# A change to a kernel

A Trainium2 kernel in raw Bass. Each change is traced through the code before it is run; then its result is given, and at the end why.

## The inputs

From the reference program:

~~~python
D_MODEL = 1024
BATCH = 1
SEQ = 256
DEPTH = 1
MEM_LEN = 256
RMS_EPS = 1e-6
SB_HEADS = 16
SB_HEAD_DIM = 64
SB_WIDTH = SB_HEADS * SB_HEAD_DIM
SB_BLOCK = 128
SSM_EXPAND = 2
SSM_INNER = SSM_EXPAND * D_MODEL
SSM_HEAD_DIM = 64
SSM_HEADS = SSM_INNER // SSM_HEAD_DIM
SSM_GROUPS = 4
SSM_STATE = 128
SSM_CONV = 4
SSM_CHUNK = 128
SSM_CONV_DIM = SSM_INNER + 2 * SSM_GROUPS * SSM_STATE
XA_HEADS = 4
XA_HEAD_DIM = D_MODEL // XA_HEADS
FFN_HIDDEN = ((8 * D_MODEL + 767) // 768) * 256
IN_SIZES = (SB_WIDTH, SB_WIDTH, SB_WIDTH, SSM_INNER, SSM_CONV_DIM, SSM_HEADS, D_MODEL, D_MODEL)
IN_WIDTH = 3 * SB_WIDTH + SSM_INNER + SSM_CONV_DIM + SSM_HEADS + 2 * D_MODEL
DEPTH_2 = 2
N_MIXERS = 3
HEAD_DIM = 64
N_MIX_HEADS = 12
MIX_WIDTH = N_MIX_HEADS * HEAD_DIM
N_MEM_HEADS = 4
MEM_WIDTH = N_MEM_HEADS * HEAD_DIM
OUT_WIDTH = MIX_WIDTH + MEM_WIDTH
Q_BLOCK = 128
MLA_Q_RANK = 256
MLA_KV_RANK = 128
MLA_NOPE_DIM = 64
MLA_ROPE_DIM = 32
MLA_V_DIM = 64
ROPE_THETA = 10000.0
def setup_inputs(seed=0):
    out = dict(first_inputs(seed))
    for name, value in second_inputs(seed + 1).items():
        if name != "x":
            out[name + "_2"] = value
    return out
def setup_inputs(seed=0):
    import zlib
    import numpy as np
    out = dict(_drawn_inputs(seed))
    spreads = {}
    factors = {'conv_b': 5.692,
     'g_ssm_norm': 3.977,
     'g_post_mix': 3.158,
     'g_pre_xa': 4.147,
     'g_mem': 2.731,
     'g_post_xa': 3.94,
     'g_pre_ffn': 3.745,
     'g_post_ffn': 5.345,
     'norm_mix_2': 3.481,
     'mem_norm_2': 8.0,
     'mem_q_gain_2': 8.0,
     'mem_k_gain_2': 8.0,
     'fox_q_gain_2': 8.0,
     'fox_k_gain_2': 8.0,
     'mla_qa_norm_2': 8.0,
     'mla_kva_norm_2': 5.242,
     'mla_q_gain_2': 8.0,
     'mla_k_gain_2': 8.0,
     'ffn_conv_b_2': 8.0}
    for name, (base, spread) in spreads.items():
        noise = np.random.default_rng([zlib.crc32(name.encode()), seed]).standard_normal(out[name].shape)
        drawn = base * np.exp(spread * noise) if base else spread * noise
        out[name] = jnp.asarray(drawn.astype(out[name].dtype))
    for name, factor in factors.items():
        out[name] = (out[name] * factor).astype(out[name].dtype)
    return out
~~~

## The kernel

This version passes the check below. Parts that the changes do not touch are left out, as marked.

~~~python
from contextlib import ExitStack
import math
import concourse.bass as bass
from concourse import mybir
F32 = mybir.dt.float32
F32R = mybir.dt.float32r
I32 = mybir.dt.int32
ALU = mybir.AluOpType
ACT = mybir.ActivationFunctionType
AX = mybir.AxisListType.X
P = 128
SEQ = 256
MT = SEQ // P
D = 1024
KD = D // P
EPS = 1e-6
# ... lines 17 to 26 left out
FFN = 2816
FT = FFN // P
# ... lines 29 to 33 left out
HEADS, HD = 12, 64
MIX = HEADS * HD
MEM_HEADS = 4
# ... lines 37 to 42 left out
Q_RANK, KV_RANK, ROPE = 256, 128, 32
# ... lines 44 to 70 left out
    def at(self, *key):
        assert key not in self.counts, (self.name, key)
        self.n += 1
        self.counts[key] = self.n * self.unit
        return self.sem, self.unit
    def by(self, *key):
        return self.sem, self.unit if self.known is None else self.known[key]
# ... lines 78 to 91 left out
        self.X = [self.X_both[:, part, :, :] for part in range(2)]
# ... lines 93 to 96 left out
        self.res = self.sb("res", [P, MT, D])
        self.ident, self.ones, self.upto, self.beyond, self.neg_from, self.neg_ones, self.strict, self.causal = (
            self.sb(name, [P, P]) for name in ("ident", "ones", "upto", "beyond", "neg_from", "neg_ones", "strict", "causal"))
        self.half_neg = self.sb("half_neg", [P, 64])
        self.cols = self.sb("cols", [P, 5 * P])
# ... lines 102 to 105 left out
        self.parts = self.sb("norm_parts", [P, 20])
# ... lines 107 to 114 left out
        self.psum_a, self.psum_b, self.psum_c = (
            self.ctx.enter_context(nc.psum_tensor(n, [P, w], F32)) for n, w in (("psum_a", 1024), ("psum_b", 1024), ("psum_c", 2048)))
# ... lines 117 to 126 left out
        self.junk_rows = self.put("junk_rows", [P, MT, D], y_lo_at + half)
        at = self.top = -(-self.top // 128) * 128
# ... lines 129 to 144 left out
        self.gain = self.put("gain", [P, D], at + 32768)
# ... lines 146 to 151 left out
        self.hid = [self.put(n, [P, 2, SEQ], o, F32R) for n, o in (("ffn_hidden_hi", at), ("ffn_hidden_lo", at + 2048))]
# ... lines 153 to 156 left out
        self.both = self.put("ffn_both", [P, 2, 2, SEQ], at + 23040)
# ... lines 158 to 177 left out
        self.k_r = self.put("mla_k_r", [P, MT, ROPE], at + 2048)
# ... lines 179 to 185 left out
        self.mem_rstd = self.put("mla_mem_rstd", [P, MT, MEM_HEADS], at + 27104)
# ... lines 187 to 211 left out
        def halves(unit, mat, col, n=512, k0=0, first=0):
            for h in range(2):
                block((unit, first + h), mat, k0 + 4 * h, 4, col, n)
        def square(unit, mat, col=0):
# ... lines 216 to 267 left out
        for layer in range(2):
# ... lines 269 to 279 left out
        self.bank = {name: (self.psum_a, self.psum_b)[j % 2] for j, (name, _) in enumerate(UNITS)}
# ... lines 281 to 284 left out
        self.before = {name: UNITS[j - 2] for j, (name, _) in enumerate(UNITS) if j >= 2}
        del self.before["fmq"], self.before["fvf"]
        self.col_of, at = {}, 0
# ... lines 288 to 301 left out
        self.rounded, self.split, self.used = new("rounded"), new("split"), new("used")
# ... lines 303 to 309 left out
        self.part_made, self.norm_part, self.post_part = new("part_made"), new("norm_part"), new("post_part")
        self.res_added, self.post_sq_act, self.post_gain_dve, self.post_sums, self.post_mean, self.post_root = (
            new(n) for n in ("res_added", "post_sq_act", "post_gain_dve", "post_sums", "post_mean", "post_root"))
# ... lines 313 to 364 left out
    for p, (key, parts) in enumerate(k.pieces):
# ... lines 366 to 377 left out
def act_split(k, n=2):
    act = k.nc.scalar
    for p in range(k.act_split_at, min(k.act_split_at + n, len(k.pieces))):
        (key, parts), s = k.pieces[p], p % SLOTS
        size = parts[0][1] * parts[0][2]
        act.wait_ge(*k.arrived[s].by(*key, parts[-1][0]))
        if p >= SLOTS:
            act.wait_ge(*k.used.by(*k.pieces[p - SLOTS][0]))
        act.activation(k.w_hi[:, s, 0:size], k.raw[:, s, 0:size], ACT.Copy).then_inc(*k.rounded.at(*key))
    k.act_split_at += n
# ... lines 388 to 390 left out
        (key, parts), s = k.pieces[p], p % SLOTS
# ... lines 392 to 398 left out
    key, parts = k.pieces[k.dve_split_at]
    n = parts[0][1] * parts[0][2]
    at = slice(n * j // of, n * (j + 1) // of)
# ... lines 402 to 408 left out
    key, parts = k.pieces[p]
# ... lines 410 to 413 left out
    key, s, at = quarter_of(k, k.act_split_at, h)
# ... lines 415 to 420 left out
def dve_split_quarter(k, h, in_one=False):
    dve = k.nc.vector
    key, s, at = quarter_of(k, k.dve_split_at, h)
    dve.wait_ge(*(k.rounded.by(*key) if in_one else k.rounded_part.by(*key, h)))
    dve.tensor_tensor(k.w_lo[:, s, at], k.raw[:, s, at], k.w_hi[:, s, at].bitcast(F32), ALU.subtract).then_inc(
        *(k.split.at(*key) if h == QUARTERS - 1 else k.split_part.at(*key, h)))
    k.dve_split_at += h == QUARTERS - 1
def three(k, out_ap, l, r, start, stop):
    pe = k.nc.tensor
    pe.matmul(out_ap, l[0], r[0], start=start, stop=False, skip_group_check=True)
    pe.matmul(out_ap, l[0], r[1], start=False, stop=False, skip_group_check=True)
    return pe.matmul(out_ap, l[1], r[0], start=False, stop=stop, skip_group_check=True)
def piece_of(k, key, nk, n):
    s = k.place[key] % SLOTS
    return [w[:, s, 0:nk * n].rearrange("p (k n) -> p k n", n=n) for w in (k.w_hi, k.w_lo)]
def pe_bank(k, unit):
    pe = k.nc.tensor
    before, engines = k.before.get(unit, ("", ""))
# ... lines 439 to 443 left out
    pe, ps = k.nc.tensor, k.bank[unit]
# ... lines 445 to 457 left out
    pe, ps = k.nc.tensor, k.bank[unit]
# ... lines 459 to 471 left out
def pe_natural_half(k, ps, key, act_in, n, half, after=None):
# ... lines 473 to 476 left out
        kk = half * 4 + kt
# ... lines 478 to 486 left out
def act_copy_out(k, unit, dst, scale=1.0):
    act, ps = k.nc.scalar, k.bank[unit]
    act.wait_ge(*k.used.by(unit, 1))
    act.activation(dst, tiles_of(ps[:, 0:512], dst.shape[1]), ACT.Copy, scale=scale).then_inc(*k.out_act.at(unit))
def dve_copy_out(k, unit, dst, scale=1.0):
    dve, ps = k.nc.vector, k.bank[unit]
# ... lines 493 to 495 left out
    at = 8 + 4 * which
    k.nc.scalar.activation(k.junk_rows[:, 0, :], src[:, 0, :], ACT.Square, accum_out=k.squares[:, at:at + 1]).then_inc(*k.norm_sq_act.at(tag))
def dve_norm_sums(k, tag, src, which=0):
    dve, at = k.nc.vector, 8 + 4 * which
    dve.scalar_tensor_tensor(out=k.junk_rows[:, 1, :], in0=src[:, 1, :], scalar=1.0, in1=src[:, 1, :], op0=ALU.mult, op1=ALU.mult,
                             accum_out=k.squares[:, at + 1:at + 2]).then_inc(*k.norm_sq_dve.at(tag))
    sums = k.squares[:, at:at + 2]
# ... lines 503 to 506 left out
    pool, at = k.nc.gpsimd, 8 + 4 * which
# ... lines 508 to 510 left out
    dve, at = k.nc.vector, 8 + 4 * which
# ... lines 512 to 514 left out
    act, at = k.nc.scalar, 8 + 4 * which
    act.wait_ge(*k.norm_root.by(tag))
    act.activation(k.normed_rows[:, 0, :], src[:, 0, :], ACT.Copy, scale=k.squares[:, at + 2:at + 3]).then_inc(*k.scaled_act.at(tag))
def quarter(k, j):
    return k.psum_c[:, 512 * (j % 4):512 * (j % 4) + SEQ]
def pe_turn(k, tag, tiles=range(KD)):
# ... lines 521 to 525 left out
        ps = quarter(k, j)
# ... lines 527 to 534 left out
        ps = quarter(k, j)
# ... lines 536 to 539 left out
def act_turn(k, tag, dst, gain, kd=KD, k_to=0, quarters=False, split_after=None):
    act = k.nc.scalar
    for j in range(kd):
        act.wait_ge(*k.turned.by(tag, j))
        act.activation(dst[0][:, k_to + j, :], quarter(k, j), ACT.Copy,
                       scale=k.cols[:, gain + j:gain + j + 1]).then_inc(*k.hi_made.at(tag, j))
        if j == split_after:
            act_split(k, 1)
        if quarters and j < 2 * QUARTERS - 1:
            act_split_quarter(k, (j + 1) % QUARTERS)
def dve_turn(k, tag, dst, gain, kd=KD, k_to=0, quarters=False, splits={}):
    dve = k.nc.vector
    for j in range(kd):
        if quarters:
            dve_split_quarter(k, j % QUARTERS)
        dve.wait_ge(*k.hi_made.by(tag, j))
        dve.scalar_tensor_tensor(out=dst[1][:, k_to + j, :], in0=quarter(k, j), scalar=k.cols[:, gain + j:gain + j + 1],
                                 in1=dst[0][:, k_to + j, :].bitcast(F32), op0=ALU.mult, op1=ALU.subtract).then_inc(*k.lo_made.at(tag, j))
        if j in splits:
            dve_split_quarter(k, splits[j], True)
def part(c):
    return slice(512 * c, 512 * c + 512)
def act_norm_parts(k, tag, ready):
    for m, c in PARTS:
        k.nc.scalar.wait_ge(*ready(m, c))
        k.nc.scalar.activation(k.junk_rows[:, m, part(c)], k.res[:, m, part(c)], ACT.Square,
                               accum_out=k.parts[:, 2 * m + c:2 * m + c + 1]).then_inc(*k.norm_sq_act.at(tag, m, c))
def dve_norm_means(k, tag):
    dve, x = k.nc.vector, k.parts
    for m in range(MT):
        dve.wait_ge(*k.norm_sq_act.by(tag, m, 0))
        dve.tensor_scalar(x[:, 4 + m:5 + m], x[:, 2 * m:2 * m + 1], 1.0 / D, EPS, ALU.mult, ALU.add).then_inc(*k.norm_part.at(tag, m))
        dve.wait_ge(*k.norm_part.by(tag, m))
        dve.wait_ge(*k.norm_sq_act.by(tag, m, 1))
        dve.scalar_tensor_tensor(out=x[:, 6 + m:7 + m], in0=x[:, 2 * m + 1:2 * m + 2], scalar=1.0 / D, in1=x[:, 4 + m:5 + m], op0=ALU.mult,
                                 op1=ALU.add).then_inc(*k.norm_mean.at(tag, m))
def act_first_squares(k):
    act = k.nc.scalar
    for m in range(MT):
        act.wait_ge(*k.x_in[m, 0].by("x"))
        act.activation(k.junk_rows[:, m, part(0)], k.res[:, m, part(0)], ACT.Square,
                       accum_out=k.parts[:, 2 * m:2 * m + 1]).then_inc(*k.norm_sq_act.at("mix", m, 0))
def dve_first_norm(k):
    dve, x = k.nc.vector, k.parts
    def squares(m):
        rows = k.res[:, m, part(1)]
        dve.wait_ge(*k.x_in[m, 1].by("x"))
        dve.scalar_tensor_tensor(out=k.junk_rows[:, m, part(1)], in0=rows, scalar=1.0, in1=rows, op0=ALU.mult, op1=ALU.mult,
                                 accum_out=x[:, 2 * m + 1:2 * m + 2]).then_inc(*k.norm_sq_dve.at("mix", m))
# ... lines 589 to 605 left out
def pool_norm_roots(k, tag):
    pool = k.nc.gpsimd
    for m in range(MT):
        pool.wait_ge(*k.norm_mean.by(tag, m))
        pool.tensor_tensor(k.parts[:, 8 + m:9 + m], k.parts[:, 6 + m:7 + m], k.half_neg[:, 0:1], ALU.pow).then_inc(*k.norm_root.at(tag, m))
def dve_norm_second(k, tag):
    dve = k.nc.vector
    dve.wait_ge(*k.norm_root.by(tag, 1))
    for c in range(2):
        dve.tensor_scalar(k.normed_rows[:, 1, part(c)], k.res[:, 1, part(c)], k.parts[:, 9:10], None, ALU.mult).then_inc(
            *k.scaled_dve.at(tag, 1, c))
def act_norm_first(k, tag):
    act = k.nc.scalar
    act.wait_ge(*k.norm_root.by(tag, 0))
    for c in range(2):
        act.activation(k.normed_rows[:, 0, part(c)], k.res[:, 0, part(c)], ACT.Copy, scale=k.parts[:, 8:9]).then_inc(
            *k.scaled_act.at(tag, 0, c))
# ... lines 623 to 626 left out
def pe_warm(k, ps, n):
    for _ in range(n):
        k.nc.tensor.matmul(ps[:, 0:P], k.ident[:], k.ident[:], start=True, stop=True)
# ... lines 630 to 632 left out
        mm = pe.transpose(quarter(k, j)[:, m * P:(m + 1) * P], k.normed_rows[:, m, j * P:(j + 1) * P], k.ident[:])
        if m:
            mm.then_inc(*k.turned.at(tag, j))
def pe_turn_parts(k, tag):
    pe = k.nc.tensor
    pe.wait_ge(*k.scaled_act.by(tag, 0, 0))
    pe_turn_rows(k, tag, 0)
    pe.wait_ge(*k.scaled_dve.by(tag, 1, 0))
    pe_turn_rows(k, tag, 1)
def pe_turn_late(k, tag, kk):
    pe = k.nc.tensor
    if kk == 0:
        pe.wait_ge(*k.scaled_act.by(*((tag, 1, 1) if tag == "mix" else (tag, 0, 1))))
        if tag != "mix":
            pe.wait_ge(*k.scaled_dve.by(tag, 1, 1))
    for j in (4 + 2 * kk, 5 + 2 * kk):
        pe.wait_ge(*k.lo_made.by(tag, j - 4))
        for m in range(MT):
            mm = pe.transpose(quarter(k, j)[:, m * P:(m + 1) * P], k.normed_rows[:, m, j * P:(j + 1) * P], k.ident[:])
        mm.then_inc(*k.turned.at(tag, j))
def act_post_parts(k, tag, last):
    for m, c in PARTS:
        k.nc.scalar.wait_ge(*(k.part_made.by(tag, m, c) if (m, c) != (1, 1) else k.used.by(*last)))
        k.nc.scalar.activation(k.junk_rows[:, m, part(c)], k.psum_c[:, D * m + 512 * c:D * m + 512 * c + 512], ACT.Square,
                               accum_out=k.parts[:, 10 + 2 * m + c:11 + 2 * m + c]).then_inc(*k.post_sq_act.at(tag, m, c))
# ... lines 658 to 690 left out
def act_cross_post(k, m, c):
    act = k.nc.scalar
    act.wait_ge(*(k.part_made.by("xo", 0, 1) if (m, c) == (0, 1) else k.used.by(f"xo{c}", 1)))
    act.activation(k.junk_rows[:, m, part(c)], cross_bank(k, m, c), ACT.Square,
                   accum_out=k.parts[:, 10 + 2 * m + c:11 + 2 * m + c]).then_inc(*k.post_sq_act.at("xo", m, c))
# ... lines 696 to 727 left out
def dve_add_parts(k, key, last):
    dve = k.nc.vector
    for m, c in PARTS:
        dve.wait_ge(*(k.part_made.by(*key, m, c) if (m, c) != (1, 1) else k.used.by(*last)))
        r = k.res[:, m, part(c)]
        dve.tensor_tensor(r, k.psum_c[:, D * m + 512 * c:D * m + 512 * c + 512], r, ALU.add).then_inc(*k.res_added.at(*key, m, c))
# ... lines 734 to 738 left out
    act.activation(ps[1], ps[1], ACT.Square, accum_out=sums[1]).then_inc(*k.out_act.at(unit))
# ... lines 740 to 790 left out
        for at in range(0, P, ROPE):
# ... lines 792 to 815 left out
        mm = pe.transpose(ps[:, j * P:j * P + n], k.stage[0:n, j, :], k.ident[0:n, 0:n])
# ... lines 817 to 835 left out
        mm = pe.matmul(z[:, b, SEQ:384], k.k_t[r, j, P:SEQ], k.q_t[r, j, P:SEQ], start=False, stop=False, skip_group_check=True)
# ... lines 837 to 844 left out
        mm = pe.matmul(z[:, b, SEQ:384], k.neg_from[:], L[:, SEQ:384], start=False, stop=True, skip_group_check=True)
# ... lines 846 to 923 left out
    pe, ps = k.nc.tensor, k.bank["att0"]
# ... lines 925 to 985 left out
    act, ps = k.nc.scalar, k.bank[f"ga{c}"]
# ... lines 987 to 996 left out
    act, ps = k.nc.scalar, k.bank[unit]
# ... lines 998 to 1002 left out
    dve, ps = k.nc.vector, k.bank[unit]
# ... lines 1004 to 1014 left out
    pe, ps = k.nc.tensor, k.bank["dt"]
# ... lines 1016 to 1028 left out
        mm = pe.transpose(dt_turn_bank(k)[:, SSM_HEADS * m:SSM_HEADS * (m + 1)], dt_rows(k)[:, m * P:(m + 1) * P],
                          k.ident[0:SSM_HEADS, 0:SSM_HEADS])
# ... lines 1031 to 1041 left out
    dve, ps = k.nc.vector, k.bank["dt"]
# ... lines 1043 to 1060 left out
    at = k.col_of[name] + tap * (XBC // P) + j
    return k.cols[:, at:at + 1]
def act_conv_first(k, unit, u, tile):
    act, ps = k.nc.scalar, k.bank[unit]
    act.wait_ge(*k.used.by(unit, 1))
    for j in range(4):
        t = act.activation(k.conv[:, u, j, :], ps[:, j * SEQ:(j + 1) * SEQ], ACT.Identity,
                           scale=conv_col(k, "conv_w", 3, tile + j), bias=conv_col(k, "conv_b", 0, tile + j))
# ... lines 1069 to 1076 left out
    dve, ps = k.nc.vector, k.bank[unit]
# ... lines 1078 to 1132 left out
        ps = k.bank[unit]
# ... lines 1134 to 1177 left out
        mm = pe.matmul(cb[:, P * c:P * c + P], k.b_t[:, g, P * c:P * c + P], k.c_t[:, g, P * c:P * c + P], start=c == 0, stop=True,
                       skip_group_check=True)
# ... lines 1180 to 1278 left out
        at = 512 * c + (4 * q + h) * SSM_HD
        mm = pe.matmul(k.psum_c[:, at:at + SSM_HD], k.rows[:, g % 2, 2 * c + q, h, :], k.xc[:, g % 2, c, 4 * q + h, :],
                       start=q == 0 and h == 0, stop=True, skip_group_check=True)
# ... lines 1282 to 1428 left out
def act_z_squares(k, g):
# ... lines 1430 to 1433 left out
    for m in range(MT):
        act.activation(k.gated[:, u, m, :], k.y_n[:, m, g * GW:(g + 1) * GW], ACT.Square,
                       accum_out=k.small[:, 8 * u + m:8 * u + m + 1]).then_inc(*k.z_sq.at(g, m))
def dve_z_mean(k, g):
    dve, u = k.nc.vector, g % 2
    sums = k.small[:, 8 * u:8 * u + 2]
# ... lines 1440 to 1462 left out
    at = k.col_of["g_ssm_norm"] + g * 4 + j
# ... lines 1464 to 1468 left out
        (hi, _), src, gain = z_part(k, g, j)
        act.activation(hi, src, ACT.Copy, scale=gain).then_inc(*k.z_hi.at(g, j))
def dve_z_turn(k, g):
    dve = k.nc.vector
    for bank in range(2):
# ... lines 1474 to 1491 left out
def dve_ssm_merge(k, c):
# ... lines 1493 to 1495 left out
    for j in range(2):
        tiles = slice(4 * c + 2 * j, 4 * c + 2 * j + 2)
# ... lines 1498 to 1504 left out
def act_ssm_merge(k, c):
    act = k.nc.scalar
    for j in range(2):
        tiles = slice(4 * c + 2 * j, 4 * c + 2 * j + 2)
# ... lines 1509 to 1512 left out
    ang, kk, red, posf = (k.rot[:, j, :, :] for j in range(4))
# ... lines 1514 to 1528 left out
        for part in two_pi:
# ... lines 1530 to 1558 left out
def act_exp(k, i, b, prob, peak, total, causal):
    act, sc = k.nc.scalar, score_of(k, b)
    act.wait_ge(*k.peak_in.by(i, b))
    for m, (lo, hi) in enumerate(row_parts(causal)):
        act.activation(prob[:, b, lo:hi], sc[:, lo:hi], ACT.Exp, bias=peak[:, b, m:m + 1],
                       accum_out=total[:, b, m:m + 1]).then_inc(*k.exped.at(i, b, m))
# ... lines 1565 to 1600 left out
def pe_cross_scores(k, i):
# ... lines 1602 to 1605 left out
    for b in range(2):
        tiles = range(4 * i + 2 * b, 4 * i + 2 * b + 2)
# ... lines 1608 to 1695 left out
def dve_cross_out(k, i):
    dve, key = k.nc.vector, ("xa", i)
    for b in range(2):
        (hi, lo), o = cross_out(k, i, b)
        dve.wait_ge(*k.o_hi.by(key, b))
        dve.tensor_tensor(lo, o, hi.bitcast(F32), ALU.subtract).then_inc(*k.o_lo.at(key, b))
def ffn_ps(k, h):
    return (k.psum_a, k.psum_b)[h % 2]
def pe_gate_up_first(k, ps, w, after):
    pe = k.nc.tensor
    pe.wait_ge(*k.hi_made.by(after, 0))
# ... lines 1707 to 1710 left out
    pe.wait_ge(*k.lo_made.by(after, 0))
# ... lines 1712 to 1715 left out
def pe_gate_up(k, tag, h, after=None):
    pe, ps, key = k.nc.tensor, ffn_ps(k, h), (tag, "gu", h)
    pe.wait_ge(*k.split.by(*key))
    w = piece_of(k, key, KD, SEQ)
    if h >= 2:
        pe.wait_ge(*k.ffn_both.by(tag, h - 2, 1))
    if after:
        pe_gate_up_first(k, ps, w, after)
    for kt in range(1 if after else 0, KD):
        if after:
            pe.wait_ge(*k.lo_made.by(after, kt))
# ... lines 1727 to 1732 left out
        if after and kt == 1:
            pe_turn_late(k, after, 1)
    mm.then_inc(*k.used.at(*key))
def pe_down(k, tag, h):
    pe, u, key = k.nc.tensor, h % 2, (tag, "dn", h)
    pe.wait_ge(*k.split.by(*key))
    w = [x[:, 0, :] for x in piece_of(k, key, 1, D)]
    pe.wait_ge(*k.ffn_lo.by(tag, h))
    for m in range(MT):
        for n in range(2):
            mm = three(k, k.psum_c[:, D * m + 512 * n:D * m + 512 * n + 512], [x[:, u, m * P:(m + 1) * P] for x in k.hid],
                       [x[:, 512 * n:512 * n + 512] for x in w], h == 0, True)
# ... lines 1745 to 1750 stand in the diff
def act_hidden(k, tag, h, layer):
    act, u = k.nc.scalar, h % 2
    if h >= 2:
        act.wait_ge(*k.ffn_h.by(tag, h - 2))
    if layer is None:
        act.wait_ge(*k.ffn_both.by(tag, h, 0))
        act.activation(k.pre[:, u, 0, :], k.both[:, u, 0, :], ACT.Silu).then_inc(*k.ffn_pre.at(tag, h, 0))
        return
    for j in range(2):
        act.wait_ge(*k.ffn_both.by(tag, h, j))
        act.activation(k.pre[:, u, j, :], k.both[:, u, j, :], ACT.Identity, scale=ffn_col(k, "ffn_conv_w_2", layer, 2, j, h),
# ... lines 1762 to 1764 left out
def dve_hidden(k, tag, h, layer):
# ... lines 1766 to 1768 left out
    for j in range(2):
        dve.tensor_reduce(k.both[:, u, j, :], ps[:, 512 * j:512 * j + 512].rearrange("p (n t) -> p t n", n=2), AX,
                          ALU.add).then_inc(*k.ffn_both.at(tag, h, j))
# ... lines 1772 to 1774 left out
    if layer is None:
        dve.wait_ge(*k.ffn_both.by(tag, h, 1))
# ... lines 1777 to 1793 left out
    dve.tensor_tensor(k.hid[1][:, u, :], k.h32[:, u, :], k.hid[0][:, u, :].bitcast(F32), ALU.subtract).then_inc(*k.ffn_lo.at(tag, h))
def pool_hidden(k, tag, h):
    pool, u = k.nc.gpsimd, h % 2
    pool.wait_ge(*k.ffn_h.by(tag, h))
    if h >= 2:
        pool.wait_ge(*k.used.by(tag, "dn", h - 2))
    pool.tensor_copy(k.hid[0][:, u, :], k.h32[:, u, :]).then_inc(*k.ffn_hi.at(tag, h))
def pe_ffn(k, tag, norm):
    pe = k.nc.tensor
    pe_gate_up(k, tag, 0, norm)
    for h in range(1, FT):
        if tag == "ffn" and h == 6:
            pe.wait_ge(*k.k_mem_in.by())
        pe_gate_up(k, tag, h)
        if tag == "ffn" and h == 5:
            pe.wait_ge(*k.ffn_both.by(tag, 4, 1))
# ... lines 1810 to 1816 stand in the diff
    act.preload_act_table_set("silu_and_others")
    for h in range(FT):
        if layer is None and h == 2:
            act_memory_norm(k)
        act_split(k, 2 if h else 1)
# ... lines 1822 to 1824 left out
def dve_ffn(k, tag, layer):
# ... lines 1826 to 1828 left out
    for h in range(FT):
# ... lines 1830 to 1843 left out
def act_head_sums(k, key, squares, x):
    for m in range(MT):
        k.nc.scalar.activation(squares(m), x(m), ACT.Square).then_inc(*k.head_sq.at(key, m))
def dve_head_sums(k, key, sums, squares):
    dve = k.nc.vector
    for m in range(MT):
        dve.wait_ge(*k.head_sq.by(key, m))
        dve.tensor_reduce(sums[:, m, :], squares(m), AX, ALU.add).then_inc(*k.head_sum.at(key, m))
def dve_head_mean(k, key, sums, dim):
    k.nc.vector.tensor_scalar(sums, sums, 1.0 / dim, EPS, ALU.mult, ALU.add).then_inc(*k.head_mean.at(key))
def pool_head_root(k, key, sums):
    pool, n = k.nc.gpsimd, sums.shape[2]
    pool.wait_ge(*k.head_mean.by(key))
    pool.tensor_tensor(sums, sums, k.half_neg[:, 0:MT * n].rearrange("p (m h) -> p m h", m=MT), ALU.pow).then_inc(*k.head_root.at(key))
def dve_out(k, layer):
    dve = k.nc.vector
    for m, c in PARTS:
        dve.wait_ge(*(k.used.by("out", layer, c, 0) if m else k.part_made.by("out", layer, m, c)))
# ... lines 1862 to 1934 left out
def dve_fox_sums(k, unit):
    dve = k.nc.vector
    _, n, at = fox_rows(k, unit)
    sums = k.fox_rstd[:, :, at, 0:n // HD]
# ... lines 1939 to 1944 left out
def pool_fox_rows(k, unit):
    pool = k.nc.gpsimd
    dst, n, at = fox_rows(k, unit)
    sums = k.fox_rstd[:, :, at, 0:n // HD]
# ... lines 1949 to 2088 left out
def act_fox_exp(k, n):
# ... lines 2090 to 2092 left out
    for b in range(2):
        act.wait_ge(*k.peak_in.by(x.key, b, 1))
        for m, (lo, hi) in enumerate(x.parts):
            act.activation(x.prob[:, b, lo:hi], x.score[b][:, lo:hi], ACT.Exp, bias=k.fpeak[:, x.u, b, m:m + 1],
                           accum_out=k.ftotal[:, x.u, b, m:m + 1]).then_inc(*k.exped.at(x.key, b, m))
# ... lines 2098 to 2192 left out
def take(stream, n):
    for _ in range(n):
        next(stream)
# ... lines 2196 to 2414 left out
def act_lat_squares(k):
    act, ps, sums = k.nc.scalar, k.bank["mla0"], k.squares[:, 0:4]
    act.wait_ge(*k.used.by("mla0", 1))
    for j, (at, n) in enumerate(((0, Q_RANK), (Q_RANK, KV_RANK))):
        for m in range(MT):
            t = act.activation(lat_squares(k, m, at, n), ps[:, 512 * m + at:512 * m + at + n], ACT.Square,
# ... lines 2421 to 2434 stand in the diff
    pool.wait_ge(*k.lat_mean.by())
    pool.tensor_tensor(k.squares[:, 4:8], k.squares[:, 0:4], k.half_neg[:, 0:4], ALU.pow).then_inc(*k.lat_root.at())
def act_lat_scale(k):
    act, ps, root = k.nc.scalar, k.bank["mla0"], k.squares[:, 4:8]
    act.wait_ge(*k.lat_root.by())
    for j, (at, n) in enumerate(((0, Q_RANK), (Q_RANK, KV_RANK))):
        t = act.activation(k.lat_rows[:, 0, at:at + n], ps[:, at:at + n], ACT.Copy, scale=root[:, 2 * j:2 * j + 1])
# ... lines 2442 to 2450 left out
def pe_lat_turn(k):
# ... lines 2452 to 2454 left out
    for j in range(3):
        for m in range(MT):
            mm = pe.transpose(lat_turn_bank(k, j)[:, P * m:P * m + P], k.lat_rows[:, m, j * P:(j + 1) * P], k.ident[:])
        mm.then_inc(*k.turned.at("lat", j))
def act_lat_hi(k, j):
    act, gain = k.nc.scalar, k.col_of["mla_qa_norm_2"] + j
    act.wait_ge(*k.turned.by("lat", j))
    act.activation(k.Y[0][:, KD + j, :], lat_turn_bank(k, j), ACT.Copy, scale=k.cols[:, gain:gain + 1]).then_inc(
        *k.hi_made.at("lat", j))
def dve_lat_lo(k, j):
    dve, gain = k.nc.vector, k.col_of["mla_qa_norm_2"] + j
    dve.wait_ge(*k.hi_made.by("lat", j))
    dve.scalar_tensor_tensor(out=k.Y[1][:, KD + j, :], in0=lat_turn_bank(k, j), scalar=k.cols[:, gain:gain + 1],
                             in1=k.Y[0][:, KD + j, :].bitcast(F32), op0=ALU.mult, op1=ALU.subtract).then_inc(*k.lo_made.at("lat", j))
# ... lines 2469 to 2528 left out
def dve_up_queries(k, g):
    dve, sums = k.nc.vector, k.mla_rstd[:, 0, g, :, :]
# ... lines 2531 to 2534 left out
    dve.tensor_scalar(sums, sums, 1.0 / QK, EPS, ALU.mult, ALU.add).then_inc(*k.head_mean.at("mla_q", g))
def dve_up_means(k, g):
    dve, sums = k.nc.vector, k.mla_rstd[:, 1, g, :, :]
    dve.wait_ge(*k.head_sq.by("mla_k", g))
    dve.tensor_reduce(sums, k.lat_sq_rows[:, :, 4 * QK:4 * QK + SEQ].rearrange("p m (h d) -> p m h d", d=HD), AX, ALU.add).then_inc(
        *k.head_sum.at("mla_k", g))
def dve_up_key_means(k, g):
    dve, sums = k.nc.vector, k.mla_rstd[:, 1, g, :, :]
    dve.wait_ge(*k.head_sum.by("mla_k", g))
    dve.wait_ge(*k.extra_in.by(1))
    dve.tensor_tensor(sums, sums, k.extra[:, :].unsqueeze(2).to_broadcast([P, MT, 4]), ALU.add).then_inc(*k.head_sum.at("mla_k", g, "all"))
    dve.wait_ge(*k.head_sum.by("mla_k", g, "all"))
    dve.tensor_scalar(sums, sums, 1.0 / QK, EPS, ALU.mult, ALU.add).then_inc(*k.head_mean.at("mla_k", g))
def pool_up_root(k, what, g):
    pool, sums = k.nc.gpsimd, k.mla_rstd[:, ("q", "k").index(what), g, :, :]
    pool.wait_ge(*k.head_mean.by(f"mla_{what}", g))
    pool.tensor_tensor(sums, sums, k.half_neg[:, 0:4 * MT].rearrange("p (m h) -> p m h", m=MT), ALU.pow).then_inc(
        *k.head_root.at(f"mla_{what}", g))
def dve_up_keys(k, g):
# ... lines 2554 to 2556 left out
    dve.tensor_tensor(k.k_nope[:, :, g, :].rearrange("p m (h d) -> p m h d", d=HD), up_keys(k)[:, :, :, 0:HD],
                      k.mla_rstd[:, 1, g, :, :].unsqueeze(3).to_broadcast([P, MT, 4, HD]), ALU.mult).then_inc(*k.up_dve.at("k", g))
def pool_rope_keys(k, g):
    pool = k.nc.gpsimd
    pool.wait_ge(*k.head_root.by("mla_k", g))
    pool.wait_ge(*k.rope_step.by("k", "turned"))
    for m in range(MT):
        shared = k.k_r[:, m, :].unsqueeze(1).unsqueeze(1).to_broadcast([P, 2, 2, ROPE])
        root = k.mla_rstd[:, 1, g, m, :].rearrange("p (j b) -> p j b", j=2).unsqueeze(3).to_broadcast([P, 2, 2, ROPE])
        t = pool.tensor_tensor(rope_tiles(k.k_rope[:, :, g, :], m, 0, ROPE), shared, root, ALU.mult)
    t.then_inc(*k.k_rope_in.at(g))
def act_lat_memory(k):
    act, ps = k.nc.scalar, k.psum_b
    act.wait_ge(*k.used.by("mla1", 0))
    rows = ps[:, :].rearrange("p (m n) -> p m n", m=MT)[:, :, 0:MEM_W]
    act.activation(k.mem_q[:, :, :], rows, ACT.Copy).then_inc(*k.head_copy_act.at("mla1"))
    act.activation(k.lat_sq_rows[:, :, 4 * QK:4 * QK + MEM_W], rows, ACT.Square).then_inc(*k.out_act.at("mla1"))
def dve_lat_memory(k):
    dve = k.nc.vector
    dve.wait_ge(*k.out_act.by("mla1"))
# ... lines 2577 to 2583 stand in the diff
        self.n, self.i, self.u, self.memory = n, i, n % 2, i >= HEADS // 2
        self.key = ("mla", n)
        self.before = ("mla", n - 1)
        if self.memory:
            j = i - HEADS // 2
# ... lines 2589 to 2591 left out
            self.gain = k.head_cols[:, 14:15]
            self.root = k.mem_rstd[:, :, 2 * j:2 * j + 2]
# ... lines 2594 to 2609 left out
def pe_lat_rope(k, g):
# ... lines 2611 to 2613 left out
    before = ("mla", 2 * g + 1)
    pe.wait_ge(*k.qk_in.by(before))
    if g:
        pe.wait_ge(*k.qk_in_v.by(before))
# ... lines 2618 to 2620 left out
    mm.then_inc(*k.qk_turned.at("mla", "rope", g))
def act_lat_rope(k, g):
    act = k.nc.scalar
    act.wait_ge(*k.qk_turned.by("mla", "rope", g))
    act.activation(k.lat_rope_t[:, g % 2, 0, :], fox_turn_bank(k)[:, 0:SEQ], ACT.Copy, scale=k.head_cols[:, 13:14]).then_inc(
# ... lines 2626 to 2693 left out
def act_lat_exp(k, n):
# ... lines 2695 to 2697 left out
    for b in range(2):
        act.wait_ge(*k.peak_in.by(x.key, b))
        for m, (lo, hi) in enumerate(x.parts):
            act.activation(x.prob[:, b, lo:hi], x.score[b][:, lo:hi], ACT.Exp, bias=k.fpeak[:, x.u, b, m:m + 1], scale=x.root[:, m, b:b + 1],
                           accum_out=k.ftotal[:, x.u, b, m:m + 1]).then_inc(*k.exped.at(x.key, b, m))
def mla_products(k):
# ... lines 2704 to 2707 left out
    for g in range(3):
# ... lines 2709 to 2712 left out
        for kk in range(2):
            if g == 0:
                pe.wait_ge(*k.lo_made.by("lat", 1))
# ... lines 2716 to 2723 left out
        else:
            pe.wait_ge(*k.out_act.by("mla1"))
            pe.wait_ge(*k.lo_made.by("lat", 2))
# ... lines 2727 to 2731 left out
def lat_out(k, c, half, by_rows=False):
# ... lines 2733 to 2738 left out
    pe.wait_ge(*k.split.by(*key))
    w = piece_of(k, key, 4, 512)
    turns = range(4) if half else range(4, PAIRS)
    for n in turns:
        i = FOX_ORDER[n]
        pe.wait_ge(*k.o_lo.by(("mla", n)))
        for m in range(MT):
            mm = three(k, ps[:, 512 * m:512 * m + 512], [y[:, i, m * P:(m + 1) * P] for y in k.Y], [x[:, i % 4, :] for x in w], n == 0,
# ... lines 2747 to 2752 left out
def pe_lat_attend(k, n):
    pe_fox_turn_prob(k, n, LatPair)
    if n < PAIRS - 1:
        pe_lat_turn_pair(k, n + 1)
    pe_fox_weigh(k, n, LatPair)
    if n < PAIRS - 1:
# ... lines 2759 to 2767 stand in the diff
    pe_lat_turn_pair(k, 0)
    pe_lat_scores(k, 0)
    take(p, 3)
    pe_lat_attend(k, 0)
    take(p, 3)
# ... lines 2773 to 2801 left out
    k.nc.tensor.wait_ge(*k.o_lo.by(("mla", 7)))
# ... lines 2803 to 2951 left out
def tensor_program(k):
    pe, A, B = k.nc.tensor, k.psum_a, k.psum_b
# ... lines 2954 to 3011 left out
    for half in range(2):
        tiles = natural_tiles(k, k.bank["vx0"], ("vx0", half), k.Y, 512, 4 * half, 4, 0, KD)
# ... lines 3014 to 3026 left out
        pe.wait_ge(*k.post_gain_dve.by("xo", m, 0))
    take(natural_tiles(k, k.bank["kv2"], ("kv2", 0), k.Y, MEM_W, 0, KD, 0, KD, after="mem2"), KD)
    pe_turn_parts(k, "pre_ffn")
    pe.wait_ge(*k.out_act.by("kv2", 0))
    pe.wait_ge(*k.out_dve.by("kv2", 0))
# ... lines 3032 to 3039 stand in the diff
        pe_ffn(k, f"ffn{layer}", f"ffn{layer}")
def scalar_program(k):
    act, col = k.nc.scalar, k.col_of
    sq = k.squares
    load_rows(k, act, k.first_rows, *NAMES[0])
# ... lines 3045 to 3049 left out
    act_turn(k, "mix", k.X, col["g_pre_mix"], quarters=True)
    for name, dst, scale in (("q", k.q_t, SB_DIM ** -0.5), ("k", k.k_t, 1.0)):
# ... lines 3052 to 3109 left out
    act.wait_ge(*k.res_added.by("mix", 0))
# ... lines 3111 to 3128 left out
    act_turn(k, "mem2", k.Y, col["mem_norm_2"])
# ... lines 3130 to 3134 left out
    act_norm_parts(k, "pre_ffn", lambda m, c: k.res_added.by("xo", m, c))
    act_norm_first(k, "pre_ffn")
    act_memory(k, 0)
    act_turn(k, "pre_ffn", k.X, col["g_pre_ffn"])
    act_ffn(k, "ffn", None)
    act_split(k, 1)
# ... lines 3141 to 3149 stand in the diff
        act_norm_parts(k, f"ffn{layer}", lambda m, c: k.res_added.by("out", layer, m, c))
# ... lines 3151 to 3158 stand in the diff
    act.wait_ge(*k.stored.by(MT - 1, 1))
def vector_program(k):
    dve, col = k.nc.vector, k.col_of
    dve_columns(k, "first", [(0, 8)], k.psum_b)
    dve_first_norm(k)
    dve.wait_ge(*k.cols_in.by("first"))
    dve_turn(k, "mix", k.X, col["g_pre_mix"], quarters=True)
    for name, dst, scale in (("q", k.q_t, SB_DIM ** -0.5), ("k", k.k_t, 1.0)):
        for c in range(2):
            dve_split(k)
            dve_copy_out(k, f"{name}{c}", dst[:, 4 * c + 2:4 * c + 4, :], scale)
# ... lines 3170 to 3227 left out
    dve.wait_ge(*k.res_added.by("mix", 1))
# ... lines 3229 to 3246 left out
    dve_turn(k, "mem2", k.Y, col["mem_norm_2"])
    dve.wait_ge(*k.gain_in.by("xo"))
    dve_cross_post(k, 1)
    dve_norm_means(k, "pre_ffn")
    dve_norm_second(k, "pre_ffn")
    dve_memory(k, 0)
    dve_turn(k, "pre_ffn", k.X, col["g_pre_ffn"])
    dve_ffn(k, "ffn", None)
    dve.wait_ge(*k.gain_in.by("ffn"))
    dve_post_parts(k, "ffn", k.ffn_out, k.ffn_gain)
# ... lines 3257 to 3264 stand in the diff
        dve_out(k, layer)
        dve_norm_means(k, f"ffn{layer}")
# ... lines 3267 to 3276 stand in the diff
    gpsimd_ssd(k)
    pool.wait_ge(*k.z_turned.by(3))
    pool.dma_start(k.mem[:, :, :], ins["mem"][0].rearrange("(m p) d -> p m d", p=P)).then_inc(*k.mem_in.at("mem"))
    pool.dma_start(k.gain[:, :], ins["g_post_mix"][0].partition_broadcast(P)).then_inc(*k.gain_in.at("mix"))
    pool_norm(k, "mem", 1)
# ... lines 3282 to 3285 left out
    pool.dma_start(k.gain[:, :], ins["g_post_xa"][0].partition_broadcast(P)).then_inc(*k.gain_in.at("xo"))
    pool_norm(k, "mem2", 1)
    pool_post_roots(k, "xo")
    pool_norm_roots(k, "pre_ffn")
    pool.wait_ge(*k.turned.by("mem2", KD - 1))
    pool.dma_start(k.ffn_gain[:, :], ins["g_post_ffn"][0].partition_broadcast(P)).then_inc(*k.gain_in.at("ffn"))
    pool_ffn(k, "ffn")
    pool_post_roots(k, "ffn")
    pool_norm_roots(k, "fox")
# ... lines 3295 to 3301 stand in the diff
_OUTS = [((1, SEQ, D), "float32")]
def kernel(**inputs):
    import numpy as _np
    import concourse.bacc as _bacc
# ... lines 3306 to 3322 left out
~~~

## The check

Each version is built for the chip and then run in the instruction-level simulator with its race detector on. The run must end, and the outputs must be finite and agree with the reference within bounds. A version can fail by a data race, a semaphore race, a deadlock, NaN or inf, wrong values, a read of memory that it has not written, or a refusal by the build. The simulator fills memory that was never written with NaN and refuses most reads of bytes that still belong to an earlier tile. The race detector takes semaphore waits and drains, with what follows from them, as order. Queue order serves between TensorE's matmuls and transposes, except in the row-tile case below; on another engine it does not order a compute instruction's write after an earlier compute instruction's read, whatever the distance. It also counts as data races, when nothing orders them, two engines on one PSUM bank and 32-partition quadrant, reads included; two matmuls from different row tiles of one tiling mode into one bank and quadrant; and two Pool instructions in which different Q7 cores both read or both write the same 16 partitions, the cores being counted from each operand's start partition. A wait on an engine's compute instruction covers its earlier compute instructions. Most reads of SBUF or PSUM bytes last written under another tensor's name are refused, padding included.

## Change 1, to the kernel above

~~~diff
--- before.py
+++ after.py
@@ -1745,6 +1745,89 @@
             if h == FT - 1 and (m, n) != (1, 1):
                 mm.then_inc(*k.part_made.at(tag, m, n))
     mm.then_inc(*k.used.at(*key))
+LATE_PARTS = [(m, c) for c in range(2) for m in range(MT)]
+def pe_down_by_columns(k, tag, h):
+    pe, u, key = k.nc.tensor, h % 2, (tag, "dn", h)
+    pe.wait_ge(*k.split.by(*key))
+    w = [x[:, 0, :] for x in piece_of(k, key, 1, D)]
+    pe.wait_ge(*k.ffn_lo.by(tag, h))
+    for m, n in LATE_PARTS:
+        if (m, n) == (1, 1):
+            pe_turn_raw(k, "mla", range(4))
+        mm = three(k, k.psum_c[:, D * m + 512 * n:D * m + 512 * n + 512], [x[:, u, m * P:(m + 1) * P] for x in k.hid],
+                   [x[:, 512 * n:512 * n + 512] for x in w], False, True)
+        if (m, n) != (1, 1):
+            mm.then_inc(*k.part_made.at(tag, m, n))
+    mm.then_inc(*k.used.at(*key))
+def raw_tile(k, j):
+    b, c = k.psum_b, k.psum_c
+    ps, at = ((b, 0), (b, 512), (c, 0), (c, D), (c, 512), (c, D + 512))[j % 6]
+    return ps[:, at:at + SEQ]
+def pe_turn_raw(k, tag, tiles):
+    pe = k.nc.tensor
+    pe.wait_ge(*k.res_added.by("ffn0", 1, 0 if 0 in tiles else 1))
+    if 0 in tiles:
+        pe.wait_ge(*k.ffn_both.by("ffn0", FT - 1, 1))
+    for j in tiles:
+        if j >= 6:
+            pe.wait_ge(*k.lo_made.by(tag, j - 6))
+        for m in range(MT):
+            mm = pe.transpose(raw_tile(k, j)[:, m * P:(m + 1) * P], k.res[:, m, j * P:(j + 1) * P], k.ident[:])
+        mm.then_inc(*k.turned.at(tag, j))
+def act_raw_hi(k, tag, gain, tiles):
+    act = k.nc.scalar
+    for j in tiles:
+        act.wait_ge(*k.turned.by(tag, j))
+        act.activation(k.X[0][:, j, :], raw_tile(k, j), ACT.Copy, scale=k.cols[:, gain + j:gain + j + 1]).then_inc(*k.hi_made.at(tag, j))
+def act_raw_squares(k, tag, before):
+    act = k.nc.scalar
+    for m, c in LATE_PARTS:
+        act.wait_ge(*k.res_added.by(before, m, c))
+        act.activation(k.junk_rows[:, m, part(c)], k.res[:, m, part(c)], ACT.Square,
+                       accum_out=k.parts[:, 2 * m + c:2 * m + c + 1]).then_inc(*k.norm_sq_act.at(tag, m, c))
+def dve_raw_lo(k, tag, gain, j):
+    dve = k.nc.vector
+    dve.wait_ge(*k.hi_made.by(tag, j))
+    dve.scalar_tensor_tensor(out=k.X[1][:, j, :], in0=raw_tile(k, j), scalar=k.cols[:, gain + j:gain + j + 1],
+                             in1=k.X[0][:, j, :].bitcast(F32), op0=ALU.mult, op1=ALU.subtract).then_inc(*k.lo_made.at(tag, j))
+def dve_raw_part(k, m, c):
+    dve, r = k.nc.vector, k.res[:, m, part(c)]
+    dve.wait_ge(*(k.part_made.by("ffn0", m, c) if (m, c) != (1, 1) else k.used.by("ffn0", "dn", FT - 1)))
+    dve.tensor_tensor(r, k.psum_c[:, D * m + 512 * c:D * m + 512 * c + 512], r, ALU.add).then_inc(*k.res_added.at("ffn0", m, c))
+def dve_raw_norm(k, tag):
+    dve, x = k.nc.vector, k.parts
+    dve.wait_ge(*k.norm_sq_act.by(tag, 1, 1))
+    dve.tensor_tensor(x[:, 4:6], x[:, 0:4].rearrange("p (m c) -> p m c", c=2)[:, :, 0], x[:, 0:4].rearrange("p (m c) -> p m c", c=2)[:, :, 1],
+                      ALU.add).then_inc(*k.norm_part.at(tag))
+    dve.wait_ge(*k.norm_part.by(tag))
+    dve.tensor_scalar(x[:, 6:8], x[:, 4:6], 1.0 / D, EPS, ALU.mult, ALU.add).then_inc(*k.norm_mean.at(tag))
+    dve.wait_ge(*k.norm_mean.by(tag))
+    dve.tensor_scalar(x[:, 4:6], x[:, 6:8], EPS, None, ALU.mult).then_inc(*k.norm_part.at(tag, "eps"))
+def dve_enter_latent(k, gain):
+    dve_raw_part(k, 0, 0)
+    dve_raw_part(k, 1, 0)
+    dve_raw_part(k, 0, 1)
+    dve_raw_lo(k, "mla", gain, 0)
+    dve_split_quarter(k, 1, True)
+    dve_raw_lo(k, "mla", gain, 1)
+    dve_raw_part(k, 1, 1)
+    dve_split_quarter(k, 2, True)
+    dve_raw_lo(k, "mla", gain, 2)
+    dve_split_quarter(k, 3, True)
+    dve_raw_lo(k, "mla", gain, 3)
+    for j in range(4, KD):
+        dve_raw_lo(k, "mla", gain, j)
+        dve_split_quarter(k, j - 4, True)
+    dve_raw_norm(k, "mla")
+def act_enter_latent(k, gain):
+    act_raw_hi(k, "mla", gain, range(4))
+    act_raw_squares(k, "mla", "ffn0")
+    act_split(k, 1)
+    act_raw_hi(k, "mla", gain, range(4, KD))
+def pool_raw_root(k, tag):
+    pool = k.nc.gpsimd
+    pool.wait_ge(*k.norm_mean.by(tag))
+    pool.tensor_tensor(k.parts[:, 8:10], k.parts[:, 6:8], k.half_neg[:, 0:2], ALU.pow).then_inc(*k.norm_root.at(tag))
 def ffn_col(k, name, layer, tap, j, h):
     at = k.col_of[name] + (layer * 6 + tap * 2 + j if name == "ffn_conv_w_2" else layer * 2 + j) * FT + h
     return k.cols[:, at:at + 1]
@@ -1810,7 +1893,7 @@
             pe_memory_keys(k)
         if h < FT - 2:
             pe_down(k, tag, h - 1)
-    for h in range(FT - 3, FT):
+    for h in range(FT - 3, FT - (tag == "ffn0")):
         pe_down(k, tag, h)
 def act_ffn(k, tag, layer):
     act = k.nc.scalar
@@ -2421,14 +2504,17 @@
                                accum_out=sums[:, 2 * j + m:2 * j + m + 1])
     t.then_inc(*k.lat_sq.at())
     at = Q_RANK + KV_RANK
+    act.wait_ge(*k.norm_root.by("mla"))
     for m in range(MT):
-        t = act.activation(k.k_r[:, m, :], ps[:, 512 * m + at:512 * m + at + ROPE], ACT.Copy)
+        t = act.activation(k.k_r[:, m, :], ps[:, 512 * m + at:512 * m + at + ROPE], ACT.Copy, scale=k.parts[:, 8 + m:9 + m])
     t.then_inc(*k.k_r_in.at())
 def dve_lat_mean(k):
     dve, sums = k.nc.vector, k.squares[:, 0:4]
     dve.wait_ge(*k.lat_sq.by())
+    dve.wait_ge(*k.norm_part.by("mla", "eps"))
     for j, n in enumerate((Q_RANK, KV_RANK)):
-        t = dve.tensor_scalar(sums[:, 2 * j:2 * j + 2], sums[:, 2 * j:2 * j + 2], 1.0 / n, EPS, ALU.mult, ALU.add)
+        t = dve.scalar_tensor_tensor(out=sums[:, 2 * j:2 * j + 2], in0=sums[:, 2 * j:2 * j + 2], scalar=1.0 / n, in1=k.parts[:, 4:6],
+                                     op0=ALU.mult, op1=ALU.add)
     t.then_inc(*k.lat_mean.at())
 def pool_lat_root(k):
     pool = k.nc.gpsimd
@@ -2577,7 +2663,9 @@
     dve.tensor_reduce(k.mem_rstd[:, :, :], k.lat_sq_rows[:, :, 4 * QK:4 * QK + MEM_W].rearrange("p m (h d) -> p m h d", d=HD), AX,
                       ALU.add).then_inc(*k.head_sum.at("mla_mem"))
     dve.wait_ge(*k.head_sum.by("mla_mem"))
-    dve_head_mean(k, "mla_mem", k.mem_rstd[:, :, :], HD)
+    dve.scalar_tensor_tensor(out=k.mem_rstd[:, :, :], in0=k.mem_rstd[:, :, :], scalar=1.0 / HD,
+                             in1=k.parts[:, 4:6].unsqueeze(2).to_broadcast([P, MT, MEM_HEADS]), op0=ALU.mult,
+                             op1=ALU.add).then_inc(*k.head_mean.at("mla_mem"))
 class LatPair:
     def __init__(self, k, n):
         i = FOX_ORDER[n]
@@ -2759,9 +2847,9 @@
         pe_lat_scores(k, n + 1)
 def pe_mla(k):
     p = mla_products(k)
-    for kk in range(2):
-        take(p, 1)
-        pe_turn_late(k, "mla", kk)
+    k.nc.tensor.wait_ge(*k.ffn_both.by("ffn0", FT - 2, 1))
+    take(p, 2)
+    pe_turn_raw(k, "mla", range(4, KD))
     take(p, 6)
     take(p, 8)
     pe_lat_turn(k)
@@ -3032,8 +3120,11 @@
     pe_ffn(k, "ffn", "pre_ffn")
     take(natural_tiles(k, k.bank["kv2_values"], ("kv2", 1), k.Y, MEM_W, 0, KD, 0, KD), KD)
     for layer, (mixer, tag) in enumerate(((pe_fox, "fox"), (pe_mla, "mla"))):
-        pe_warm(k, A, 10 if layer else 2)
-        pe_turn_parts(k, tag)
+        if layer == 0:
+            pe_warm(k, A, 2)
+            pe_turn_parts(k, tag)
+        else:
+            pe_down_by_columns(k, "ffn0", FT - 1)
         mixer(k)
         pe_warm(k, k.psum_c, 10)
         pe_turn_parts(k, f"ffn{layer}")
@@ -3141,9 +3232,11 @@
     act_post_parts(k, "ffn", ("ffn", "dn", FT - 1))
     act_norm_parts(k, "fox", lambda m, c: k.res_added.by("ffn", m, c))
     for layer, (mixer, tag) in enumerate(((act_fox, "fox"), (act_mla, "mla"))):
-        act_norm_first(k, tag)
-        act_turn(k, tag, k.X, col["norm_mix_2"] + KD * layer, split_after=3 if layer else None)
-        if layer == 0:
+        if layer:
+            act_enter_latent(k, col["norm_mix_2"] + KD)
+        else:
+            act_norm_first(k, tag)
+            act_turn(k, tag, k.X, col["norm_mix_2"])
             act_memory(k, 1)
             act_split(k, 1)
         mixer(k)
@@ -3151,8 +3244,6 @@
         act_norm_first(k, f"ffn{layer}")
         act_turn(k, f"ffn{layer}", k.X, col["norm_ffn_2"] + KD * layer)
         act_ffn(k, f"ffn{layer}", layer)
-        if layer == 0:
-            act_norm_parts(k, "mla", lambda m, c: k.res_added.by("ffn0", m, c))
     for m, c in PARTS:
         act.wait_ge(*k.res_added.by("ffn1", m, c))
         act.dma_start(k.out[0, m * P:(m + 1) * P, part(c)], k.res[:, m, part(c)]).then_inc(*k.stored.at(m, c))
@@ -3257,8 +3348,10 @@
     dve_norm_means(k, "fox")
     dve_norm_second(k, "fox")
     for layer, (mixer, tag) in enumerate(((dve_fox, "fox"), (dve_mla, "mla"))):
-        dve_turn(k, tag, k.X, col["norm_mix_2"] + KD * layer, splits=({2: 1, 4: 2, 6: 3}, {0: 1, 1: 2, 2: 3, 4: 0, 5: 1, 6: 2, 7: 3})[layer])
-        if layer == 0:
+        if layer:
+            dve_enter_latent(k, col["norm_mix_2"] + KD)
+        else:
+            dve_turn(k, tag, k.X, col["norm_mix_2"], splits={2: 1, 4: 2, 6: 3})
             dve_memory(k, 1)
             dve_split(k, 1)
         mixer(k)
@@ -3267,10 +3360,8 @@
         dve_norm_second(k, f"ffn{layer}")
         dve_turn(k, f"ffn{layer}", k.X, col["norm_ffn_2"] + KD * layer)
         dve_ffn(k, f"ffn{layer}", layer)
-        dve_add_parts(k, (f"ffn{layer}",), (f"ffn{layer}", "dn", FT - 1))
-        if layer == 0:
-            dve_norm_means(k, "mla")
-            dve_norm_second(k, "mla")
+        if layer:
+            dve_add_parts(k, (f"ffn{layer}",), (f"ffn{layer}", "dn", FT - 1))
 def gpsimd_program(k):
     pool, ins = k.nc.gpsimd, k.ins
     gpsimd_constants(k)
@@ -3295,7 +3386,7 @@
     pool_fox(k)
     pool_norm_roots(k, "ffn0")
     pool_ffn(k, "ffn0")
-    pool_norm_roots(k, "mla")
+    pool_raw_root(k, "mla")
     pool_mla(k)
     pool_norm_roots(k, "ffn1")
     pool_ffn(k, "ffn1")
~~~

### Trace

1. The diff in order.
 - `pe_down_by_columns`: last ffn0 down step, parts in `LATE_PARTS` order (0,0),(1,0),(0,1),(1,1), `psum_c`, `part_made`, `used`.
 - `raw_tile`/`pe_turn_raw`: transposes of un-normed `k.res` into `psum_b` and `psum_c` banks, `turned`.
 - `act_raw_hi`, `dve_raw_lo`: `X[0]`, `X[1]`, `hi_made`, `lo_made`.
 - `act_raw_squares`, `dve_raw_part`, `dve_raw_norm`, `pool_raw_root`: `junk_rows`, `parts[0:10]`, `res`, `norm_*`.
 - `pe_ffn`: last down dropped for ffn0.
 - `act_lat_squares`: k_r scaled by `parts[:, 8+m]`. `dve_lat_mean`, `dve_lat_memory`: eps term from `parts[:, 4:6]`.
 - `pe_mla`: take 2, then turn tiles 4 to 7. The programs replace the old mla norm, turn and warm-up.

2. Down count. FT = 22. `if h < FT - 2: pe_down(k, tag, h - 1)` gives downs 0 to 18. `range(FT - 3, FT - 1)` gives 19 and 20 for ffn0, and `pe_down_by_columns` gives 21. Each once, so `used.at("ffn0","dn",21)` and the three `part_made` keys are registered once. `start=False` is right because h = 0 started each bank.

3. PSUM for tiles 0 to 3: b bank 0, b bank 1, c bank 0, c bank 2. Could the transposes overwrite unread sums? c banks 0 and 2 hold parts (0,0) and (1,0). PE waits `res_added.by("ffn0", 1, 0)`, and DVE adds (0,0), then (1,0), so both reads are covered. `psum_b` last held gate/up 21 (odd), and PE waits `ffn_both.by("ffn0", 21, 1)`, DVE's second reduction of it. Then the (1,1) matmuls go to c bank 3. A transpose clears has_written bits only in its own bank, so the sum in bank 3 survives (the Trainium skill, PSUM page, puts the zero region at one bank). Part (0,1) was finished before, in bank 1, and DVE reads it while PE is in b0, b1, c0, c2, c3: no shared bank.

4. Tiles 4 to 7: c bank 1, c bank 3, b bank 0, b bank 1. The wait is `res_added("ffn0",1,1)`, DVE's last read of the down sums in c; (0,1) is earlier. Tile 6 waits `lo_made("mla",0)`, tile 7 `lo_made("mla",1)`; each lo followed `hi_made`, so ACT's read of the same bank is over too. ACT reading tile j+1 while DVE reads tile j: successive tiles are always in different banks (b0,b1,c0,c2,c1,c3,b0,b1). Tile 0 and tile 6 share b0, separated by the wait. DVE's `dve_raw_part(1,1)` reads c3 while ACT is at most on tile 3 in c2, as ACT's tile 5 needs `turned` 5 after that add. Closed.

5. Deadlock check. DVE: adds (0,0),(1,0),(0,1) need only PE's first three parts. `dve_raw_lo(0)` needs hi 0, which needs turned 0, which needs res_added (1,0): already given. `dve_raw_part(1,1)` needs `used dn 21`; PE's call for tiles 0 to 3 has no j >= 6 wait, so PE reaches it. lo 2, quarter 3, lo 3 follow. lo 4 needs hi 4: ACT first does squares (res_added (1,1) given), then `act_split(k, 1)`, then turned 4. PE reaches tile 4 after `take(p, 2)`, which needs quarters 0 and 1 of the first mla piece (done before lo 4) and lo 0 and 1. Tiles 6 and 7 need lo 0 and 1. No circle.

6. Split bookkeeping. The removed `splits` for layer 1 gave quarters 1,2,3 after j = 0,1,2 and 0,1,2,3 after j = 4 to 7. The new code issues 1,2,3 and then j-4 = 0,1,2,3. ACT's one split was at `split_after=3` and still precedes DVE's quarter 0 of that piece; its `used` wait concerns a piece SLOTS earlier, and every ffn0 down is finished by then since (1,1) was added. SLOTS itself is in a left-out line; for one slot only would that be the first mla piece, and the earlier order had the same split before those products completed.

7. Generator and psum_a. `take(p, 2)` replaces two takes of 1; 2+6 is 8 k-tiles as before. `ffn_both.by("ffn0", 20, 1)` frees `psum_a`, the bank that `act_lat_squares` reads as mla0 if parity holds; `act_lat_memory` confirms mla1 is `psum_b`. mla1 must not write psum_b before lo 6 and 7. The products of mla0 read `X[1][:, 7]`, whose writer is lo 7, so PE has to have waited for it before mla1; the inner wait lines are left out, yet the late-turned X already required them.

8. X and res hazards. `act_raw_hi` writes `X[0]` after `turned`, which is later on PE than all ffn0 gate/up matmuls. res columns 0 to 511 are read while DVE writes only m=1, columns 512 on. ACT squares follow all relevant `res_added` waits.

9. Norm scratch. ACT writes `parts` 2m+c; its last is (1,1), exactly the one DVE waits on. `x[:,4:6]` = sums over c; `x[:,6:8]` = mean+EPS after `norm_part`; `x[:,4:6]` is rewritten after waiting `norm_mean`, so the read is over. Pool reads 6:8, writes 8:10; nobody rewrites 6:8 meanwhile. The old readers of 8:10 (ffn0 scaling) are far behind through scaled, turned and hi_made. The `junk_rows` parts are disjoint among themselves and are never read, and ffn0's earlier writes of the same bytes are far behind through scaled and turned.

10. Algebra. With r² = 1/(M+EPS), the norm of r·y is y/sqrt(mean(y²) + EPS·(M+EPS)). `x[:,4:6]` = EPS·(M+EPS), and both q/kv latents and the memory heads add it. The memory rows `mem_q` stay raw and take `mem_rstd`, consistent. k_r is not normed by itself before the head norm, and gets r explicitly by `scale=k.parts[:, 8 + m:9 + m]`, after `norm_root.by("mla")`. The shared `extra` sum must come from k_r and not from PSUM; that line is left out. The gain is per column and commutes with r.

11. Waits of the consumers. `dve_lat_mean` waits `norm_part("mla","eps")`, key distinct from ("mla",). `dve_lat_memory` has no such wait of its own; it first waits `out_act("mla1")`, ACT's Square of the mla1 rows. ACT had waited `norm_root("mla")` for k_r, which follows norm_mean but not the eps write. So the cover is `dve_lat_mean` earlier on DVE; the caller's order is left out, but mla0's latents precede mla1. Could ACT's later k_r read collide with DVE reading bank m=1 of mla0? `lat_sq` already released DVE before k_r in the passing code, so an ordering other than lat_sq had to stand: the `rounded` of ACT's split after `act_lat_squares`, which DVE waits for before `dve_lat_scale` and which still follows the moved reads.

12. Later rewrites of `parts[4:6]` by `dve_norm_means("ffn1")`: the reads are covered by `head_mean`, which Pool waits on, and whose root feeds the attention that DVE later waits for. `parts[8:10]` likewise through `k_r_in`, on which the rope keys depend.

13. Operands. `scalar_tensor_tensor` takes SBUF [P,2] with [P,2], and [P,2,4] with a step-0 broadcast. The `tensor_tensor` takes two strided [P,2] views. The fp32 transposes take `res` and `ident`, both F32. All partition starts are 0. Legal.

14. Removed blocks: `pe_turn_parts("mla")`, `pe_turn_late`, `dve_norm_means/second`, `act_norm_first/parts`, `pool_norm_roots("mla")` go together, so no visible wait refers to a missing key.

15. Weighing. No fault appears in the printed lines. The riskiest new access is the transposes into `psum_c` banks 0 and 2 in the middle of the last down step, closed by `pe.wait_ge(*k.res_added.by("ffn0", 1, 0 ...))`. What remains open sits in left-out lines: the source of `extra` and the order of `dve_lat_memory`. The forecast is a pass.

Verdict before the run: it passes the check (chance of passing: 84 in 100).

### Result

The version passed the check. It also gave the right result on a Trainium2 chip.

## Why change 1 passed

A near version failed with a data race:

~~~text
PsumBankConflict: PSUM bank conflict (core 0): Activation READ(psum_b) and the earlier PE WRITE(psum_b) both use PSUM bank 2, partitions 0-31, and nothing orders them: the earlier instruction is PE instruction #5981 and engine Activation is only synchronized with PE instructions through #5979.
Prior Instruction I-12889 :  PE Matmult out=[dt.float32@psum_b_set+384:[[1024, 128], [1, 128]]] in=[dt.float32@ident_56_set:[[128, 128], [1, 128]], dt.float32@res_55_set+1152:[[2048, 128], [1, 128]]] start_tensor_calc=True stop_tensor_calc=True is_transpose=True tile_size=(128, 128) tile_position=(0, 0)  update:S[turned]++1
[cut]
~~~

From that version to this one:

~~~diff
--- before.py
+++ after.py
@@ -1761,5 +1761,7 @@
     mm.then_inc(*k.used.at(*key))
 def raw_tile(k, j):
-    return k.psum_b[:, SEQ * j:SEQ * (j + 1)] if j < 4 else quarter(k, j)
+    b, c = k.psum_b, k.psum_c
+    ps, at = ((b, 0), (b, 512), (c, 0), (c, D), (c, 512), (c, D + 512))[j % 6]
+    return ps[:, at:at + SEQ]
 def pe_turn_raw(k, tag, tiles):
     pe = k.nc.tensor
@@ -1768,4 +1770,6 @@
         pe.wait_ge(*k.ffn_both.by("ffn0", FT - 1, 1))
     for j in tiles:
+        if j >= 6:
+            pe.wait_ge(*k.lo_made.by(tag, j - 6))
         for m in range(MT):
             mm = pe.transpose(raw_tile(k, j)[:, m * P:(m + 1) * P], k.res[:, m, j * P:(j + 1) * P], k.ident[:])
~~~

The tightest place is the pipeline of raw transposes: PE writes tile j+1 while ACT reads tile j, and both touch all four quadrants. The rule comes from the Trainium skill's PSUM page and the checker: two engines may not be in one bank and quadrant unordered, even at disjoint columns.

`((b, 0), (b, 512), (c, 0), (c, D), (c, 512), (c, D + 512))[j % 6]` gives six tiles six banks. Tiles 6 and 7 return to the banks of tiles 0 and 1, and `pe.wait_ge(*k.lo_made.by(tag, j - 6))` holds them back until DVE's read, which itself followed ACT's through `hi_made`.

The near version used `k.psum_b[:, SEQ * j:SEQ * (j + 1)]`, so tiles 0 and 1 shared a bank. The message names PE #5981 with output at `psum_b` + 384 and input at `res` + 1152: 256 + 128 and 1024 + 128, which is tile 1, m = 1. Activation was synchronized only through #5979, tile 0's second transpose, which carries `turned` for tile 0. The reader is likely `act_raw_hi` on tile 0; the printed message is cut before it. Bank 2 fits `psum_a` holding banks 0 and 1. The lines that fix it are the table and, for the reuse that the table creates, the added wait.

The trace in hindsight. The forecast was right. Step 4 decided it: it lists the banks b0, b1, c0, c2, c1, c3, b0, b1 and closes the reuse with the `lo_made` wait.

Step 8 is false in "DVE writes only m=1, columns 512 on": PE waits only for part (1,0), so DVE may still be adding part (0,1), which writes m = 0, columns 512 to 1023. The columns stay disjoint from tiles 0 to 3, so the finding holds.

Steps 6, 7, 10, 11 and 12 rest partly on left-out lines, as does step 9's statement that `junk_rows` is not read. The pass settles, for the checker, the open doubts about `extra` and the order of `dve_lat_memory`.

To carry over. When transposes on PE are pipelined with ACT and DVE reads of earlier tiles, map each tile to its 2 KiB PSUM bank rather than its columns, and for each bank used again find the wait that covers the last reader.
